# Hybrid pooling and convolution token mixer block with squared-ReLU MLP

A Trainium2 kernel in Tile, and a series of changes to it. Each change is traced through the code, then its result is given.

The kernel normalises the input with its meta tokens, runs a pooling branch and a convolution branch with sigmoid gates, projects and adds the residual, then applies an MLP with squared ReLU. Weights stream through three `raw` buffers, joined by two tiles of `big` in the MLP tail; ScalarE and VectorE split each chunk into a high and a low part, and TensorE adds up hi·hi, hi·lo and lo·hi products in six `acc` and two `misc` PSUM banks. At the start, `keep_warm` writes `idle`, `rows_to_columns` turns loaded vectors into columns of `vecs`, `meta_tokens` fills the first columns of `u`, and a loop over `k` mixes `x_tile`, `pieces_to` and `mm3`. The MLP tail is ordered by a `Plan` that simulates engine clocks and emits the work by start time. The scheduler derives all semaphores from tile accesses and gives a slot at a tile's first write.

## The inputs

The reference program's inputs, by name, type and shape:

~~~text
x: float32 [1, 256, 2048]
meta: float32 [16, 2048]
g_pre_mix: float32 [1, 2048]
w_in: float32 [1, 2048, 7168]
w_pool_grp: float32 [1, 4, 256, 256]
pool_scale: float32 [1, 1024]
w_pool_out: float32 [1, 1024, 2048]
w_dw: float32 [1, 31, 1024]
b_dw: float32 [1, 1024]
conv_ln_g: float32 [1, 1024]
conv_ln_b: float32 [1, 1024]
w_conv_out: float32 [1, 1024, 2048]
w_o: float32 [1, 2048, 2048]
g_post_mix: float32 [1, 2048]
g_pre_mlp: float32 [1, 2048]
w_up: float32 [1, 2048, 8192]
w_down: float32 [1, 8192, 2048]
g_post_mlp: float32 [1, 2048]
~~~

## The kernel

This version passes the check below. Parts that the changes do not touch are left out, as marked.

~~~python
from contextlib import ExitStack
import concourse.bass as bass
import concourse.tile as tile
from concourse import mybir
from concourse.masks import make_identity
from concourse._compat import with_exitstack
F32 = mybir.dt.float32
F32R = mybir.dt.float32r
AF = mybir.ActivationFunctionType
ALU = mybir.AluOpType
PSUM = bass.MemoryType.PSUM
P = 128
CK = 4
CW = 512
RMS_EPS = 1e-6
LN_EPS = 1e-5
class Plan:
    HOP = 0.15
    FIXED = ("PE", "SP")
    def __init__(self):
        self.work = []
        self.writer = {}
        self.readers = {}
# ... lines 24 to 40 left out
    def order(self):
# ... lines 42 to 51 left out
        for i in reversed(range(n)):
            _, cost, _, _, late = self.work[i]
            for a in after[i]:
                due[i] = min(due[i], due[a] - cost - late - self.HOP)
        missing = [len(w[3]) for w in self.work]
        free_at = [0.0] * n
        clock = {w[0]: 0.0 for w in self.work}
        queue = {e: [i for i in range(n) if self.work[i][0] == e] for e in clock}
        start = [0.0] * n
        def begin(i):
            return max(clock[self.work[i][0]], free_at[i])
        for _ in range(n):
            best = None
            for e, q in queue.items():
                can = [i for i in (q[:1] if e in self.FIXED else q) if not missing[i]]
                if not can:
                    continue
                first = min(begin(i) for i in can)
                i = min((i for i in can if begin(i) <= first + self.HOP), key=lambda i: (due[i], i))
                if best is None or begin(i) < begin(best):
                    best = i
            e, cost, _, _, late = self.work[best]
            start[best] = begin(best)
            clock[e] = start[best] + cost
            queue[e].remove(best)
            for a in after[best]:
                free_at[a] = max(free_at[a], clock[e] + late + self.HOP)
                missing[a] -= 1
        self.start = start
        return sorted(range(n), key=lambda i: (start[i], i))
    def emit(self):
        for i in self.order():
            self.work[i][2]()
@with_exitstack
def hybrid_block(ctx: ExitStack, tc: tile.TileContext, ins: dict, out: bass.AP):
# ... lines 87 to 89 left out
    T, D = x.shape
    M = meta.shape[0]
    L = M + T
    NT = T // P
    KD = D // P
    w_in = ins["w_in"][0]
    w_grp = ins["w_pool_grp"][0]
    NG, GD, _ = w_grp.shape
# ... lines 98 to 103 left out
    TAPS, CC = w_dw.shape
    PW = NG * GD
    KP = PW // P
    KC = CC // P
    FF = w_up.shape[1]
    PAD = TAPS - 1 - M
    assert PAD >= 0 and KP == KC == 8
    const = ctx.enter_context(tc.tile_pool(name="const", bufs=1))
    big = ctx.enter_context(tc.tile_pool(name="big", bufs=1))
    raws = ctx.enter_context(tc.tile_pool(name="raws", bufs=3))
    parts = ctx.enter_context(tc.tile_pool(name="parts", bufs=1))
    tmp = ctx.enter_context(tc.tile_pool(name="tmp", bufs=2))
    psA = ctx.enter_context(tc.tile_pool(name="psA", bufs=6, space=PSUM))
    psB = ctx.enter_context(tc.tile_pool(name="psB", bufs=2, space=PSUM))
    def f32(ap):
        return ap.bitcast(F32)
    def acc_tile(name):
        return psA.tile([P, CW], F32, tag="acc", name=name)
    def misc_tile(name):
        return psB.tile([P, CW], F32, tag="misc", name=name)
# ... lines 124 to 126 left out
    LATER = (0, None)
    FETCH = (0, late)
    credit = {"us": 0.0}
    def flush(n=0):
        while len(late) > n:
            late.pop(0)()
    def drain(us=None):
        credit["us"] += us or 0.0
        while pending and (us is None or credit["us"] >= pending[0][0]):
# ... lines 136 to 145 left out
            elif f is None and us is not None:
                break
        credit["us"] = min(credit["us"], pending[0][0]) if pending else 0.0
    def columns(w, k0, nk, c0, shape=(CK, CW)):
        ck, cw = shape
        return [(w[(k0 + kc) * P:(k0 + kc + ck) * P, c0:c0 + cw]
                 .rearrange("(k p) c -> p k c", p=P), shape) for kc in range(0, nk, ck)]
    NB = D // CW
    G0 = PW + 2 * CC
    HALF = (2 * CK, CW // 2)
    HALF_CW = CW // 2
# ... lines 157 to 172 left out
    PF = 2 * CW
    NP = FF // PF
    standing_chunks.update(range(len(stream), len(stream) + NB + 2))
    stream += columns(w_up, 0, KD, 0)
    stream += columns(w_up, 0, KD, CW, HALF)
    FIRST = KD // HALF[0]
    opened = []
    at = {"n": 0}
    LINE = 16
    PLACES = {n: (2, 1) for n in standing_chunks}
    KEYS = [f"{tag}{b}" for tag in ("lo", "hi") for b in range(3)]
    ready = {}
    def part_room(key, name):
        return parts.tile([P, CK * CW + 3 * LINE], F32R, tag=key, name=name)
    for key in KEYS:
        ready[key] = part_room(key, f"{key[:2]}_{key[2]}")
    def part_tile(tag, n):
        key = f"{tag}{n % 3}"
        room = ready.pop(key) if key in ready else part_room(key, f"{tag}_{n}")
        place = PLACES.get(n, (1, 1))[("hi", "lo").index(tag)]
        shift = (place - 1 - 3 * KEYS.index(key)) % 4 * LINE
        return room[:, shift:shift + CK * CW]
    def open_chunk(queues=(nc.sync,) * 4):
        n = at["n"]
        at["n"] += 1
        src, (rows, width) = stream[n]
        raw = raws.tile([P, CK * CW], F32, tag="raw", name=f"raw_{n}")
        if n in spare:
            both = big.tile([P, 2, CK * CW], F32R, tag=spare[n], name=f"parts_{n}")
            hi, lo = both[:, 0, :], both[:, 1, :]
        else:
            hi, lo = part_tile("hi", n), part_tile("lo", n)
        raw, hi, lo = (t.rearrange("p (k c) -> p k c", k=rows) for t in (raw, hi, lo))
        pieces = rows if n < FIRST + 1 else 1
        k = rows // pieces
        loads = 4 if n < FIRST else 1
        for i in range(loads):
            sl = slice(i * rows // loads, (i + 1) * rows // loads)
            queues[i].dma_start(raw[:, sl, :], src[:, sl, :])
        def high(sl):
            nc.scalar.copy(hi[:, sl, :], raw[:, sl, :])
        def low(sl):
            nc.vector.tensor_sub(lo[:, sl, :], raw[:, sl, :], f32(hi[:, sl, :]))
        def piece(i):
            def f():
                sl = slice(i * k, (i + 1) * k)
                high(sl)
                low(sl)
            return f
        todo = [piece(i) for i in range(pieces)]
        if n in spare:
            todo = [lambda: high(slice(0, rows)), lambda: low(slice(0, rows))]
        opened.append((hi, lo, todo))
    def split_pieces(c):
        while opened[c][2]:
            opened[c][2].pop(0)()
    def fetch(ahead=2):
        for c in range(ahead + 1):
            if c == len(opened) and at["n"] < len(stream):
                open_chunk()
            if c < len(opened):
                split_pieces(c)
        flush()
        return opened.pop(0)[:2]
    ident = const.tile([P, P], F32, name="ident")
    make_identity(nc, ident)
    ones = const.tile([P, P], F32, name="ones")
    nc.gpsimd.memset(ones, 1.0)
    warm = const.tile([P, 1], F32, name="warm")
    def warm_up(func):
        nc.scalar.activation(warm, ones[:, 0:1], func)
    const.tile([P, 3 * LINE], F32, name="shift")
    x_in = big.tile([P, NT, D], F32, tag="k8", bufs=2, name="x_in")
    m_in = big.tile([M, D], F32, tag="a", name="m_in")
    xv = x.rearrange("(t p) d -> p t d", p=P)
    XB = D // CW
# ... lines 249 to 252 left out
    vecs = const.tile([P, n_cols], F32, name="vecs")
    def load_rows(queue, *names):
        rows = tmp.tile([48, P], F32, tag="g", name=f"rows_{names[0]}")
        n = 0
        for name in names:
            v = ins[name][0].rearrange("(k p) -> k p", p=P)
            queue.dma_start(rows[n:n + v.shape[0], :], v)
            n += v.shape[0]
        return rows, n, names[0]
    def rows_to_columns(rows, n, name):
        pv = misc_tile(f"pv_{name}")
        nc.tensor.transpose(pv[:, :n], rows[:n, :], ident[:n, :n])
        nc.vector.tensor_copy(vecs[:, cols[name]:cols[name] + n], pv[:, :n])
    def col(name, k):
        return vecs[:, cols[name] + k:cols[name] + k + 1]
    def load_x(queue, b, ts=slice(0, NT)):
        sl = slice(b * CW, (b + 1) * CW)
        queue.dma_start(x_in[:, ts, sl], xv[:, ts, sl])
    nc.sync.dma_start(m_in, meta)
    pre_rows = load_rows(nc.scalar, "g_pre_mix")
    for t, queue in enumerate((nc.sync, nc.scalar)):
        load_x(queue, 0, slice(t, t + 1))
    open_chunk((nc.scalar, nc.sync, nc.sync, nc.sync))
    load_x(nc.scalar, 1)
    load_x(nc.sync, 2)
    open_chunk()
    load_x(nc.sync, 3)
    other_rows = load_rows(nc.gpsimd, "pool_scale", "b_dw", "conv_ln_g", "conv_ln_b", "g_pre_mlp")
    taps_in = big.tile([TAPS, CC], F32, tag="c", name="taps_in")
    nc.gpsimd.dma_start(taps_in, w_dw)
    ssq = const.tile([P, NT + 1, XB], F32, name="ssq")
    nc.gpsimd.memset(ssq, 1.0)
    warm_up(AF.Sqrt)
    idle = misc_tile("idle")
    def keep_warm(n):
        for _ in range(n):
            nc.tensor.transpose(idle[:, :P], ident, ident)
    keep_warm(14)
    rows_to_columns(*pre_rows)
    u = big.tile([P, KD, 2, -(-L // (4 * LINE)) * 4 * LINE], F32R, tag="um", name="u")[:, :, :, :L]
    def meta_tokens():
        pt = misc_tile("xm")[:, :KD * M].rearrange("p (k m) -> p k m", k=KD)
        for k in range(KD):
            nc.tensor.transpose(pt[:, k, :], m_in[:, k * P:(k + 1) * P], ident[:M, :M])
        mg = tmp.tile([P, KD, M], F32, tag="v", bufs=5, name="mg")
        g = vecs[:, cols["g_pre_mix"]:cols["g_pre_mix"] + KD]
        nc.vector.tensor_mul(mg, pt, g[:, :, None].broadcast_to([P, KD, M]))
        nc.scalar.copy(u[:, :, 0, :M], mg)
        nc.vector.tensor_sub(u[:, :, 1, :M], mg, f32(u[:, :, 0, :M]))
    meta_tokens()
    keep_warm(2)
    def x_tile(k):
        pt = acc_tile(f"xt_{k}")[:, :T]
        sl = slice(k * P, (k + 1) * P)
        for t in range(NT):
            nc.tensor.transpose(pt[:, t * P:(t + 1) * P], x_in[:, t, sl], ident)
        nc.scalar.activation(u[:, k, 0, M:], pt, AF.Copy, scale=col("g_pre_mix", k))
        nc.vector.scalar_tensor_tensor(
            u[:, k, 1, M:], pt, col("g_pre_mix", k), f32(u[:, k, 0, M:]),
            op0=ALU.mult, op1=ALU.subtract)
    def sq_tile(b, t):
        sl = slice(b * CW, (b + 1) * CW)
        junk = tmp.tile([P, CW], F32, tag="junk", bufs=1, name=f"sqx_{b}_{t}")
        src, n = (x_in[:, t, sl], P) if t < NT else (m_in[:, sl], M)
        nc.scalar.activation(junk[:n, :], src, AF.Square, accum_out=ssq[:n, t, b:b + 1])
    def rsqrt(r, q, var):
        nc.vector.reciprocal(r, q)
        nc.vector.tensor_mul(q, r, r)
        nc.vector.tensor_mul(q, q, var)
        nc.vector.tensor_scalar(q, q, -0.5, 1.5, op0=ALU.mult, op1=ALU.add)
        nc.vector.tensor_mul(r, r, q)
    rb = const.tile([P, L], F32, name="rb")
    sc = {}
    def scale_roots():
        tot = tmp.tile([P, NT + 1], F32, tag="tot", name="tot0")
        nc.vector.reduce_sum(tot, ssq, axis=mybir.AxisListType.X)
        nc.vector.tensor_scalar(tot, tot, 1.0 / D, RMS_EPS, op0=ALU.mult, op1=ALU.add)
        sc["r"] = r = const.tile([P, NT + 1], F32, name="r_in")
        q = tmp.tile([P, NT + 1], F32, tag="rs", bufs=1, name="rs_q_in")
# ... lines 332 to 335 left out
        for t in range(NT + 1):
            n = P if t < NT else M
            dg = tmp.tile([P, P], F32, tag="v", bufs=5, name=f"diag_{t}")
            nc.vector.tensor_scalar_mul(dg[:n, :n], ident[:n, :n], r[:n, t:t + 1])
            sc["diag"].append(dg)
    def scale_rows():
        pb = misc_tile("pb")
        for t, lo_, n in [(NT, 0, M)] + [(t, M + t * P, P) for t in range(NT)]:
            nc.tensor.matmul(pb[:, lo_:lo_ + n], ones[:n, :], sc["diag"][t][:n, :n],
                             start=True, stop=True)
        nc.vector.tensor_copy(rb, pb[:, :L])
    def mm3(acc, hi, lo, act, k, cs, first, last):
        off = act.shape[3] - acc.shape[1]
        for n, (w, a) in enumerate(((hi, 0), (hi, 1), (lo, 0))):
            nc.tensor.matmul(acc, w[:, k[0], cs], act[:, k[1], a, off:],
                             start=first and n == 0, stop=last and n == 2)
    def mm2_high(acc, hi, act, k, cs, start, ts=slice(0, T), stop=False):
        off = act.shape[3] - T
        nc.tensor.matmul(acc.rearrange("p (a t) -> p a t", a=2)[:, :, ts], hi[:, k[0], cs],
                         act[:, k[1], :, off + ts.start:off + ts.stop], start=start, stop=stop,
                         skip_group_check=True)
    def mm2_low(acc, lo, act, k, cs, stop=False):
        off = act.shape[3] - T
        nc.tensor.matmul(acc[:, :T], lo[:, k[0], cs], act[:, k[1], 0, off:],
                         start=False, stop=stop, skip_group_check=True)
    def mm2(acc, hi, lo, act, k, cs, first, last):
        mm2_high(acc, hi, act, k, cs, first, stop=last)
        mm2_low(acc, lo, act, k, cs, stop=last)
    def acc_tiles(name, n=CW // P):
        return [acc_tile(f"acc_{name}_{j}") for j in range(n)]
    def project(act, nk, evac, name, mm=mm2, width=CW, shape=HALF, fill=0.0):
        ck, cw = shape
        accs = [acc[:, :width] for acc in acc_tiles(name, cw // P)]
        for kc in range(nk // ck):
            hi, lo = fetch()
            for j, acc in enumerate(accs):
                for k in range(ck):
                    kk = kc * ck + k
                    mm(acc, hi, lo, act, (k, kk), slice(j * P, (j + 1) * P), kk == 0, kk == nk - 1)
                if kc == nk // ck - 1:
                    flush(1)
# ... lines 377 to 379 left out
    def halves(acc, name):
        t = tmp.tile([P, T], F32, tag="v", bufs=5, name=f"half_{name}")
        nc.scalar.copy(t, acc[:, :T])
        s = tmp.tile([P, T], F32, tag="v", bufs=5, name=f"sum_{name}")
        nc.vector.tensor_add(s, t, acc[:, T:])
        return s
    def split(dst, k, src):
        def f():
            nc.scalar.copy(dst[:, k, 0, :], src)
            nc.vector.tensor_sub(dst[:, k, 1, :], src, f32(dst[:, k, 0, :]))
        late.append(f)
    taps = const.tile([P, KC, TAPS], F32, name="taps")
    conv = {}
    gv = []
    def conv_tile(q):
        def first():
            nc.scalar.activation(conv["c"][:, q, :], conv["a"][:, q, 0:T], AF.Identity,
                                 scale=taps[:, q, 0:1], bias=col("b_dw", q))
        def tap(i):
            def f():
                c = conv["c"][:, q, :]
                nc.vector.scalar_tensor_tensor(c, conv["a"][:, q, i:i + T], taps[:, q, i:i + 1],
                                               c, op0=ALU.mult, op1=ALU.add)
            return f
        return [(0, first)] + [(0.39, tap(i)) for i in range(1, TAPS)]
    def evac_v(j, acc):
        v = tmp.tile([P, L], F32, tag="v", bufs=5, name=f"v_{j}")
        nc.vector.tensor_mul(v, acc[:, :L], rb)
        gv.append(v)
    def evac_g(j0):
        def f(j, acc):
            q = j0 + j
            g = tmp.tile([P, L], F32, tag="g", name=f"g_{q}")
            nc.vector.tensor_mul(g, acc[:, :L], rb)
            def gated():
                nc.scalar.activation(g, g, AF.Sigmoid)
                nc.vector.tensor_mul(conv["a"][:, q, PAD:], gv.pop(0), g)
                pending.extend(conv_tile(q))
            late.append(gated)
        return f
    def pieces_to(n):
        while first["split"] < min(n, (FIRST + 1) * HALF[0]):
            c = first["split"] // HALF[0]
            if c == at["n"]:
                open_chunk()
            opened[c][2].pop(0)()
            first["split"] += 1
    first = {"split": 0}
    accs = [acc[:, :L] for acc in acc_tiles("v0", HALF_CW // P)]
    squares = [(b, t) for b in range(XB) for t in range(NT + 1)]
    LEAD = 4
    for k in range(-LEAD, KD):
        if k < 0:
            x_tile(k + LEAD)
        pieces_to(k + LEAD + 1 + max(k, 0) * 8 // KD)
        if k < 0:
            continue
        if k >= HALF[0] and k % 2:
            sq_tile(*squares.pop(0))
        for j, acc in enumerate(accs):
            mm3(acc, *opened[k // HALF[0]][:2], u, (k % HALF[0], k), slice(j * P, (j + 1) * P),
                k == 0, k == KD - 1)
        if k % 2:
            for kx in range(k + LEAD - 1, min(k + LEAD + 1, KD)):
                x_tile(kx)
    del opened[:FIRST]
    def after_first():
        scale_rows()
        for j, acc in enumerate(accs):
            evac_v(j, acc)
    def tap_columns():
        rows_to_columns(*other_rows)
        pt = misc_tile("taps_t")
        for q in range(KC):
            nc.tensor.transpose(pt[:, q * 32:q * 32 + TAPS], taps_in[:, q * P:(q + 1) * P],
                                ident[:TAPS, :TAPS])
        nc.vector.tensor_copy(
            taps, pt[:, :KC * 32].rearrange("p (q t) -> p q t", t=32)[:, :, :TAPS])
        conv["a"] = big.tile([P, KC, PAD + L], F32, tag="a", name="a")
        nc.gpsimd.memset(conv["a"][:, :, :PAD], 0.0)
        conv["c"] = big.tile([P, KC, T], F32, tag="c", name="c")
    def first_g(j, acc):
        pending.append((0, lambda: evac_g(0)(j, acc)))
    def square_item(s_):
        return (0, lambda: sq_tile(*s_))
# ... lines 465 to 471 left out
    z = big.tile([P, KP, L], F32, tag="s1", name="z")
    GK = GD // P
    def evac_z(j0):
        def f(j, acc):
            nc.vector.tensor_mul(z[:, j0 + j, :], acc[:, :L], rb)
        return f
    for h in range(PW // HALF_CW):
        project(u, KD, evac_z(h * HALF_CW // P), f"z{h}", mm=mm3, width=L, fill=2.5)
    d = big.tile([P, KP, 2, T], F32R, tag="k8", bufs=2, name="d")
    sums = big.tile([P, 2 * KP - GK, L], F32, tag="k8", bufs=2, name="sums")
    def level(g):
        return (sums[:, g * GK:KP, :], sums[:, KP + (g - 1) * GK:, :])[g % 2]
    def pool_items(g):
        w = 1 << g
        src = level(g - 1)[:, GK:, :] if g else z
        dst = level(g)
        lo_ = 2 * w - 1
        q0 = g * GK
        box = {}
        def add(q):
            def f():
                nc.vector.tensor_add(dst[:, q:q + GK, lo_:], src[:, q:q + GK, lo_:],
                                     src[:, q:q + GK, lo_ - w:L - w])
            return f
        def diff():
            box["dm"] = dm = tmp.tile([P, GK, T], F32, tag="junk", bufs=1, name=f"dm_{g}")
# ... lines 498 to 501 left out
        def low():
            nc.vector.tensor_sub(d[:, q0:q0 + GK, 1, :], box["dm"], f32(d[:, q0:q0 + GK, 0, :]))
# ... lines 504 to 507 left out
    ln = {}
    def sum_items(key, dst, src):
        def add4():
            nc.vector.tensor_add(dst()[:, 0:4, :], src()[:, 0:4, :], src()[:, 4:8, :])
        def add2():
            nc.vector.tensor_add(dst()[:, 0:2, :], dst()[:, 0:2, :], dst()[:, 2:4, :])
            nc.vector.tensor_add(dst()[:, 0, :], dst()[:, 0, :], dst()[:, 1, :])
        def across():
            ln[key] = ps = misc_tile(f"cs_{key}")
            nc.tensor.matmul(ps[:, :T], ones, dst()[:, 0, :], start=True, stop=True)
        return [(1.1, add4), (1.0, add2), LATER, (0, across)]
    def ln_start():
        ln["sq"] = big.tile([P, KC, T], F32, tag="a", name="sq")
    def ln_mean():
        ln["mean"] = mean = tmp.tile([P, T], F32, tag="v", bufs=5, name="mean")
        nc.vector.tensor_scalar_mul(mean, ln["m"][:, :T], 1.0 / CC)
    QW = 4
    def wide(ap):
        return ap[:, None, :].broadcast_to([P, QW, T])
    def ln_center(q):
        def f():
            c = conv["c"][:, q:q + QW, :]
            nc.vector.tensor_sub(c, c, wide(ln["mean"]))
            late.append(lambda: nc.scalar.activation(ln["sq"][:, q:q + QW, :], c, AF.Square))
        return f
    def ln_root():
        ln["var"], ln["r"], ln["q"] = (
            tmp.tile([P, T], F32, tag="v", bufs=5, name=f"ln_{n}") for n in ("var", "r", "q"))
        nc.vector.tensor_scalar(ln["var"], ln["v"][:, :T], 1.0 / CC, LN_EPS,
                                op0=ALU.mult, op1=ALU.add)
        def root():
            nc.scalar.activation(ln["q"], ln["var"], AF.Sqrt)
            warm_up(AF.Sigmoid)
        late.append(root)
    def ln_newton():
        rsqrt(ln["r"], ln["q"], ln["var"])
# ... lines 544 to 547 left out
    def block_t(acc, hi, lo, act, kc, nk, t, ks=range(CK)):
        ts_ = slice(t * P, (t + 1) * P)
        for k in ks:
            kk = kc * CK + k
# ... lines 552 to 574 left out
    def project_t_two(act, nk, accs, two, t):
        for i, (hi, lo) in enumerate(two):
            block_t(accs[t], hi, lo, act, nk // CK - 2 + i, nk, t)
    sg = [None, None]
    def block(n):
        return slice(n * CW, (n + 1) * CW)
    def u_of(k):
        return u[:, k, :, M:]
    def evac_gate(b, n):
        def f(t, acc):
            late.append(lambda: nc.scalar.activation(sg[b][:, t, block(n)], acc, AF.Sigmoid,
                                                     scale=sc["r"][:, t:t + 1]))
        return f
    for b in range(2):
        sg[b] = big.tile([P, NT, D], F32, tag=f"s{b}", name=f"sg{b}")
        for n in range(NB):
            project_t(u_of, KD, evac_gate(b, n), f"gate{b}{n}", fill=2.5)
    y = big.tile([P, KP, 2, T], F32R, tag="k8", bufs=2, name="y")
    hi, lo = fetch()
    for g in range(NG):
        for j in range(GK):
            q = g * GK + j
            acc = (acc_tile if q < KP - 2 else misc_tile)(f"acc_grp_{q}")[:, :T]
            for k in range(GK):
                mm3(acc, hi, lo, d, (g * GK + k, g * GK + k), slice(j * P, (j + 1) * P),
                    k == 0, k == GK - 1)
            nc.scalar.activation(y[:, q, 0, :], acc, AF.Copy, scale=col("pool_scale", q))
# ... lines 602 to 604 left out
    def ln_out():
        ln["out"] = big.tile([P, KC, 2, T], F32R, tag="k8", bufs=2, name="s_act")
# ... lines 607 to 618 left out
        def swish():
            nc.vector.tensor_mul(c, c, sig)
            late.append(lambda: nc.scalar.copy(ln["out"][:, q0:q0 + QW, 0, :], c))
        def low():
            nc.vector.tensor_sub(ln["out"][:, q0:q0 + QW, 1, :], c,
                                 f32(ln["out"][:, q0:q0 + QW, 0, :]))
        return [(1.1, f) for f in (normed, swish, low)]
    def ln_act():
        a_, b_ = ln_items(0), ln_items(QW)
        pending[0:0] = [a_[0], b_[0], FETCH, a_[1], b_[1], FETCH, a_[2], b_[2]]
    pending += [(0, ln_out), (0, ln_act)]
    def evac_pool(n):
        def f(t, acc):
            nc.vector.tensor_mul(sg[0][:, t, block(n)], acc, sg[0][:, t, block(n)])
        return f
    def y_of(k):
        return y[:, k, :, :]
# ... lines 636 to 639 left out
    m = big.tile([P, LINE + KD * 2 * T], F32R, tag="um", name="m")[:, LINE:].rearrange(
        "p (k a t) -> p k a t", k=KD, a=2)
    def to_features(n, t, mt):
        def f():
            pt = misc_tile(f"mt_{n}_{t}").rearrange("p (k c) -> p k c", k=CK)
            for i in range(CK):
                nc.tensor.transpose(pt[:, i, :], mt[:, i * P:(i + 1) * P], ident)
            dst = m[:, n * CK:(n + 1) * CK, :, t * P:(t + 1) * P]
            nc.scalar.copy(dst[:, :, 0, :], pt)
            nc.vector.tensor_sub(dst[:, :, 1, :], pt, f32(dst[:, :, 0, :]))
        return f
    def evac_conv(n):
        def f(t, acc):
            mt = mts[:, (n * NT + t) % (CC // CW * 2), :]
            nc.vector.tensor_mul(mt, acc, sg[1][:, t, block(n)])
            nc.vector.tensor_add(mt, mt, sg[0][:, t, block(n)])
            blocks.append(to_features(n, t, mt))
        return f
    def s_act_of(k):
        return ln["out"][:, k, :, :]
    mts = big.tile([P, CC // CW * 2, CW], F32, tag="c", name="mts")
# ... lines 661 to 666 left out
    h1 = big.tile([P, NT, D], F32, tag="k8", bufs=2, name="h1")
    nc.gpsimd.dma_start(h1, xv)
    g_mix = big.tile([P, D], F32, tag="a", name="g_mix")
    nc.gpsimd.dma_start(g_mix, ins["g_post_mix"].broadcast_to([P, D]))
    og = big.tile([P, NT, D], F32, tag="k8", bufs=2, name="og")
    class Norm:
        def __init__(self, name):
            self.ssq = const.tile([P, NT, NB], F32, name=f"ssq_{name}")
            self.v, self.q, self.r = (const.tile([P, NT, 1], F32, name=f"{n}_{name}")
                                      for n in "vqr")
        def start(self, t):
            nc.vector.reduce_sum(self.v[:, t], self.ssq[:, t, :NB - 1], axis=mybir.AxisListType.X)
            nc.vector.tensor_scalar(self.v[:, t], self.v[:, t], 1.0 / D, RMS_EPS,
                                    op0=ALU.mult, op1=ALU.add)
        def steps(self, t, last=None):
            v, q, r = self.v[:, t], self.q[:, t], self.r[:, t]
            def root():
                nc.vector.scalar_tensor_tensor(v, self.ssq[:, t, NB - 1:] if last is None else last,
                                               1.0 / D, v, op0=ALU.mult, op1=ALU.add)
                nc.scalar.activation(q, v, AF.Sqrt)
            def newton1():
                nc.vector.reciprocal(r, q)
                nc.vector.scalar_tensor_tensor(q, r, v, r, op0=ALU.mult, op1=ALU.mult)
            def newton2():
                nc.vector.tensor_scalar(q, q, -0.5, 1.5, op0=ALU.mult, op1=ALU.add)
                nc.vector.tensor_mul(r, r, q)
            return root, newton1, newton2
        def finish(self, t):
            for f in self.steps(t):
                f()
    norm1 = Norm("mix")
    norm3 = Norm("mlp")
    def square_of(src, norm, t, n, scale=1.0):
        junk = tmp.tile([P, CW], F32, tag="junk", bufs=1, name=f"sq_{norm}_{n}_{t}")
        nc.scalar.activation(junk, src, AF.Square, scale=scale, accum_out=norm[:, t, n:n + 1])
    def last_factor(dst, acc, n):
        nc.vector.tensor_mul(dst, acc, g_mix[:, block(n)])
    def evac_o(n):
        def f(t, acc):
            square_of(acc, norm1.ssq, t, n)
            last_factor(og[:, t, block(n)], acc, n)
            if n == NB - 2:
                norm1.start(t)
        return f
    def residual(t, n):
        nc.vector.scalar_tensor_tensor(
            h1[:, t, block(n)], og[:, t, block(n)], norm1.r[:, t], h1[:, t, block(n)],
            op0=ALU.mult, op1=ALU.add)
    def m_of(k):
        return m[:, k, :, :]
# ... lines 717 to 719 left out
    def u2_tiles(t0, n, k0, nk):
        pt = misc_tile(f"ht_{t0}_{k0}").rearrange("p (k c) -> p k c", k=nk)
        for i in range(nk):
            for t in range(n):
                nc.tensor.transpose(pt[:, i, t * P:(t + 1) * P],
                                    h1[:, t0 + t, (k0 + i) * P:(k0 + i + 1) * P], ident)
        sl = slice(t0 * P, (t0 + n) * P)
        def high():
            for i in range(nk):
                nc.scalar.activation(u2[:, k0 + i, 0, sl], pt[:, i, :], AF.Copy,
                                     scale=col("g_pre_mlp", k0 + i))
        def low(i):
            nc.vector.scalar_tensor_tensor(
                u2[:, k0 + i, 1, sl], pt[:, i, :], col("g_pre_mlp", k0 + i),
                f32(u2[:, k0 + i, 0, sl]), op0=ALU.mult, op1=ALU.subtract)
        return high, low
    assert NT == 2 and NB == 4 and CK == 4
    last_o = acc_tiles("o_last", NT)
    two = project_t_but_two(m_of, KD, last_o)
    while len(opened) < 3:
        open_chunk()
    split_pieces(1)
    split_pieces(0)
    opened[2][2].pop(0)()
    project_t_two(m_of, KD, last_o, two, 0)
    def last_block(t):
        last_factor(og[:, t, block(NB - 1)], last_o[t], NB - 1)
# ... lines 747 to 751 left out
    def both(parts):
        high, low = parts
        high()
        for i in range(CK):
            low(i)
# ... lines 757 to 775 left out
    def up_high(kc, t):
        for k in range(CK):
            for j, acc in enumerate(accs):
                kk = kc * CK + k
                mm2_high(acc, ups[kc][0], u2, (k, kk), slice(j * P, (j + 1) * P),
                         t == 0 and kk == 0, slice(t * P, (t + 1) * P))
    def up_low(kc):
        for k in range(CK):
            for j, acc in enumerate(accs):
                mm2_low(acc, ups[kc][1], u2, (k, kc * CK + k), slice(j * P, (j + 1) * P))
    up_high(0, 0)
    both(u2_tiles(0, 1, 2 * CK, CK))
# ... lines 788 to 802 left out
    up_low(1)
    open_chunk()
    split_pieces(0)
    for k0 in (3 * CK, 3 * CK + 2):
# ... lines 807 to 816 left out
    KH = PF // (2 * P)
    forms = []
    for b in range(2):
        room = big.tile([P, b * LINE + KD * T], F32R, tag=f"s{b}", name=f"forms_{b}")
        forms.append(room[:, b * LINE:].rearrange("p (f k a t) -> p f k a t", f=4, k=KH, a=2))
    F_raw = big.tile([P, 2 * NT * D // 2], F32, tag="k8", bufs=2, name="F_raw")
    F = F_raw[:, :NT * D // 2].rearrange("p (t n c) -> p t n c", t=NT, n=2)
    Q = F_raw[:, NT * D // 2:].rearrange("p (f k t) -> p f k t", f=4, k=KH)
# ... lines 825 to 827 left out
    for b, tag in enumerate("ac"):
        room_of[b] = big.tile([P, CK * CW], F32, tag=tag, name=f"raw_{tag}")
    for b in range(3):
        room_of[2 + b] = raws.tile([P, CK * CW], F32, tag="raw", name=f"raw_m{b}")
    banks = {"u0": acc_tile("bank_u0"), "u1": acc_tile("bank_u1")}
    for j in range(4):
        banks[f"x{j // 2}{j % 2}"] = accs[j]
    banks["a"] = misc_tile("bank_a")
    banks["b"] = misc_tile("bank_b")
    ov = out[0].rearrange("(t p) d -> p t d", p=P)
    plan = Plan()
    FIRST_PIECE = "U1a0 U1a1 U1b0 R U1b1 P1 X1 X3"
    PIECE = "U1a0 U1a1 P1 X1 U1b0 U1b1 X3"
    NEXT = "U0a0+ P5 X2 P6 X4 P7 U0a1+ P3 U0b0+ P2 U0b1+ P4"
    LAST_PIECE = "U1a0 U1a1 Y1 U1b0 U1b1 X1 Y3 Y2 Y4 X2 X3 X4"
    steps = []
    for i in range(NP):
        text = (FIRST_PIECE + " " + NEXT if i == 0 else
                PIECE + " " + NEXT if i < NP - 1 else LAST_PIECE)
        steps += [(s[:-1], i + 1) if s[-1] == "+" else (s, i) for s in text.split()]
    products = [s for s in steps if s[0] != "R"]
    RAW_OF = {"P1": "B11", "P5": "B11", "P6": "B11", "P4": "B11", "P3": "B22", "P7": "B12",
              "P2": "B21"}
    SUM_FOR = {"P5": ("B11", "B12"), "P6": ("B11", "B22"), "P7": ("B12", "B22"),
               "P4": ("B11", "B21")}
    AT = {"B11": (0, 0), "B12": (0, 1), "B21": (1, 0), "B22": (1, 1),
          "Y1": (0, 0), "Y2": (1, 0), "Y3": (0, 1), "Y4": (1, 1),
          "X1": (0, 2), "X2": (1, 2), "X3": (0, 3), "X4": (1, 3)}
    def source(what, i):
        if what[0] == "U":
            h, pr, c = int(what[1]), "ab".index(what[2]), int(what[3])
            return columns(w_up, c * HALF[0], HALF[0], i * PF + h * CW + pr * HALF_CW, HALF)[0]
        h, n = AT[what]
        return columns(w_down, (i * 2 + h) * KH, KH, n * CW)[0]
    def raw_of(s, i):
        return (RAW_OF.get(s, s), i)
# ... lines 864 to 878 left out
    def load(r):
        src, (rows, width) = source(*r)
        room = room_at[r] = free_rooms.pop(0)
        plan.add("SP", 3.2, lambda: nc.sync.dma_start(
            room_of[room].rearrange("p (k c) -> p k c", k=rows), src),
            writes=(f"raw{room}",), late=2.0)
    def loads():
        while to_load and free_rooms:
            load(to_load.pop(0))
# ... lines 888 to 891 left out
    def weights(m_):
        while uses and uses[0][0] <= m_:
            done = len(last_use_order) - len(uses)
            _, what, raws_ = uses.pop(0)
            rooms = [room_at[r] for r in raws_]
            names = [f"raw{r}" for r in rooms]
            if what == "sum":
                a_, b_ = (room_of[r][:, :CK * CW] for r in rooms)
                plan.add("DVE", 2.29, lambda: nc.vector.tensor_add(a_, a_, b_),
                         reads=names, writes=names[:1])
            else:
                box = split_at[m_] = {}
                raw = room_of[rooms[0]][:, :CK * CW]
                n, q = first_n + m_, (first_n + m_) % 3
                if products[m_][0][0] == "U":
                    PLACES[n] = (2, 1)
                rows, width = HALF if products[m_][0][0] == "U" else (CK, CW)
                def high():
                    box["flat"] = part_tile("hi", n)
                    nc.scalar.copy(box["flat"], raw)
                    box["hi"] = box["flat"].rearrange("p (k c) -> p k c", k=rows)
                def low():
                    lo = part_tile("lo", n)
                    nc.vector.tensor_sub(lo, raw, f32(box["flat"]))
                    box["lo"] = lo.rearrange("p (k c) -> p k c", k=rows)
                plan.add("ACT", 1.91, high, reads=names, writes=(f"hi{q}",))
                plan.add("DVE", 2.29, low, reads=names + [f"hi{q}"], writes=(f"lo{q}",))
            for r in raws_:
                if last_use[r] == done:
                    free_rooms.append(room_at[r])
            loads()
    last_use_order = list(uses)
    ssq2 = const.tile([P, NT, NB], F32, name="ssq2")
    r2 = const.tile([P, NT], F32, name="r2")
    box2 = {}
    def square_h1(t, n):
        return lambda: square_of(h1[:, t, block(n)], ssq2, t, n)
    def mean2():
        box2["v"] = v = tmp.tile([P, NT], F32, tag="tot", name="tot2")
        nc.vector.reduce_sum(v, ssq2, axis=mybir.AxisListType.X)
        nc.vector.tensor_scalar(v, v, 1.0 / D, RMS_EPS, op0=ALU.mult, op1=ALU.add)
    def root2():
        box2["q"] = tmp.tile([P, NT], F32, tag="rs", bufs=1, name="rs_q_2")
        nc.scalar.activation(box2["q"], box2["v"], AF.Sqrt)
    def diag2():
        rsqrt(r2, box2["q"], box2["v"])
        box2["diag"] = []
        for t in range(NT):
            dg = tmp.tile([P, P], F32, tag="g", name=f"diag2_{t}")
            nc.vector.tensor_scalar_mul(dg, ident, r2[:, t:t + 1])
            box2["diag"].append(dg)
    def rows2():
        for t in range(NT):
            nc.tensor.matmul(banks["b"][:, t * P:(t + 1) * P], ones, box2["diag"][t],
                             start=True, stop=True)
    def up_pair(h, pr, i, accs, acc_names, s_name, s_tile):
        box = {}
        def half(j):
            def f():
                box[j] = tmp.tile([P, T], F32, tag="v", bufs=5, name=f"half_{h}{pr}{j}_{i}")
                nc.scalar.copy(box[j], accs[j][:, :T])
            return f
        def total(j):
            def f():
                if j == 0:
                    box["s"] = s_tile().rearrange("p (j t) -> p j t", j=2)
                nc.vector.tensor_add(box["s"][:, j, :], box[j], accs[j][:, T:])
            return f
# ... lines 960 to 963 left out
        if "rb" in plan.writer:
            relu_squared(*rest)
        else:
            unscaled.append(rest)
    unscaled = []
    def relu_squared(h, pr, i, s_name, box):
        ks = slice(2 * pr, 2 * pr + 2)
        G = forms[h]
        def relu():
            s = box["s"]
            nc.vector.scalar_tensor_tensor(s, s, 0.0, rb[:, None, :T].broadcast_to([P, 2, T]),
                                           op0=ALU.max, op1=ALU.mult)
        plan.add("DVE", 0.75, relu, reads=(s_name, "rb"), writes=(s_name,))
        def square():
            nc.scalar.activation(box["s"], box["s"], AF.Square)
        def a_(f):
            return box["s"][:, :, f * P:(f + 1) * P]
        def q_(f):
            return Q[:, f, ks, :]
        A = f"A{h}{pr}"
# ... lines 984 to 997 left out
        def dst(part):
            return G[:, A1:A2 + 1, ks, part, :]
        def src():
            return box["s"].rearrange("p j (f t) -> p f j t", f=2)
        plan.add("ACT", 0.68, lambda: nc.scalar.copy(dst(0), src()), reads=(s_name,), writes=(A,))
        plan.add("DVE", 0.70, lambda: nc.vector.tensor_sub(dst(1), src(), f32(dst(0))),
                 reads=(s_name, A), writes=(A + "l",))
        if i == NP - 1:
# ... lines 1006 to 1012 left out
    def split_form(b, f, name, q, q_name):
        G = forms[b]
# ... lines 1015 to 1027 left out
    def act_names(h, f):
        if f in (A1, A2):
            return [f"A{h}{pr}{l}" for pr in range(2) for l in ("", "l")]
        name = {(0, S3): "S3", (0, S1): "S1", (1, S2): "S2", (1, S4): "S4"}[h, f]
        return [name, name + "l"]
    def down(acc, box, h, f, start, stop, cs=slice(0, CW)):
        for k in range(KH):
            for n, (a_, w_) in enumerate(((0, "hi"), (0, "lo"), (1, "hi"))):
                nc.tensor.matmul(acc, forms[h][:, f, k, a_, :], box[w_][:, k, cs],
                                 start=start and k == 0 and n == 0,
                                 stop=stop and k == KH - 1 and n == 2, skip_group_check=True)
    FORM = {"P1": (0, A1), "P2": (1, A1), "P3": (1, S4), "P4": (1, A2), "P5": (0, S1),
            "P6": (1, S2), "P7": (0, S3)}
    BANK = {"P1": "a", "P6": "a", "P7": "a", "P4": "a", "P5": "b", "P3": "b", "P2": "b"}
    OPENS = ("P1", "P5", "P2")
    GIVES = {"P1": (0, 0, 1, True), "P2": (0, 0, 1, False), "P3": (0, 1, 1, False),
# ... lines 1044 to 1048 left out
        def f():
            if i == 0 and first_:
                nc.vector.tensor_scalar_mul(dst, bank, float(sign))
            else:
                (nc.vector.tensor_add if sign > 0 else nc.vector.tensor_sub)(dst, dst, bank)
        plan.add("DVE", 0.69, f, reads=(BANK[s], name), writes=(name,))
    def half_names(m_):
        q = (first_n + m_) % 3
        return [f"hi{q}", f"lo{q}"]
# ... lines 1058 to 1061 left out
            def f(j=j):
                for k in range(HALF[0]):
                    kk = c * HALF[0] + k
                    mm2(pair[j], split_at[m_]["hi"], split_at[m_]["lo"], u2, (k, kk),
                        slice(j * P, (j + 1) * P), kk == 0, kk == KD - 1)
# ... lines 1067 to 1077 left out
    LAST_BANK = {(0, 0): "a", (0, 1): "b", (1, 0): "u0", (1, 1): "u1"}
# ... lines 1079 to 1089 left out
    def product_block(m_, s, i):
        h, f = FORM[s]
        plan.add("PE", 2.72, lambda: down(banks[BANK[s]], split_at[m_], h, f, s in OPENS, True),
                 reads=half_names(m_) + act_names(h, f), writes=(BANK[s],))
        give(s, i)
# ... lines 1095 to 1139 left out
    def tokens_of(t, n):
        return (F[:, t, n, :], f"F{2 * t + n}") if n < 2 else (banks[f"x{n - 2}{t}"], f"x{n - 2}{t}")
    def dst_of(t, c0, c1):
        half_, room = c0 // (D // 2), (F, Fx)
        c0, c1 = c0 - half_ * D // 2, c1 - half_ * D // 2
        return room[half_][:, t].rearrange("p n c -> p (n c)")[:, c0:c1]
    def sum_of_squares(t, n):
        src, name = tokens_of(t, n)
        plan.add("ACT", 0.92, lambda: square_of(src, norm3.ssq, t, n), reads=(name,),
                 writes=("junk", f"ssq{t}{n}"))
    def times_g(t, n):
        src, name = tokens_of(t, n)
        plan.add("DVE", 0.69, lambda: nc.vector.tensor_mul(
            dst_of(t, n * CW, (n + 1) * CW), src, g_mlp[:, block(n)]),
            reads=(name, f"raw{room_g}"), writes=(f"out{t}{n}", name if n < 2 else f"raw{room_f}"))
    def before_last(t):
        sum_of_squares(t, NB - 2)
        times_g(t, NB - 2)
        plan.add("DVE", 0.4, lambda: norm3.start(t),
                 reads=[f"ssq{t}{n}" for n in range(NB - 1)], writes=(f"v{t}",))
# ... lines 1160 to 1165 left out
    def finish_down(t, cuts):
        for n, (c0, c1) in enumerate(zip(cuts, cuts[1:])):
            dst = dst_of(t, c0, c1)
            def f(dst=dst, c0=c0, c1=c1, queue=(nc.sync, nc.scalar)[n % 2]):
                nc.vector.scalar_tensor_tensor(dst, dst, norm3.r[:, t], h1[:, t, c0:c1],
                                               op0=ALU.mult, op1=ALU.add)
                queue.dma_start(ov[:, t, c0:c1], dst)
            plan.add("DVE", 0.7, f, reads=[f"out{t}{b}" for b in range(c0 // CW, (c1 - 1) // CW + 1)]
                     + [f"r{t}"])
    def last_of(w, s, t):
        h, n = AT[s]
        name, f = f"x{n - 2}{t}", (A1, A2)[t]
        plan.add("PE", 2.72, lambda: down(banks[name], split_at[w], h, f, False, h == 1),
                 reads=half_names(w) + act_names(h, f), writes=(name,))
# ... lines 1180 to 1190 left out
    last_ssq = const.tile([P, 2], F32, name="last_ssq")
    for e, cs in enumerate(col_halves):
# ... lines 1193 to 1197 left out
        def half_done(e=e, cs=cs):
            s_ = tmp.tile([P, HALF_CW], F32, tag="v", bufs=5, name=f"last_{e}")
            nc.vector.tensor_add(s_, Fx[:, 1, 1, cs], banks["ab"[e]][:, cs])
            junk = tmp.tile([P, CW], F32, tag="junk", bufs=1, name=f"sq_last_{e}")
# ... lines 1202 to 1215 left out
_INS = ["x", "meta", "g_pre_mix", "w_in", "w_pool_grp", "pool_scale", "w_pool_out", "w_dw",
        "b_dw", "conv_ln_g", "conv_ln_b", "w_conv_out", "w_o", "g_post_mix", "g_pre_mlp",
        "w_up", "w_down", "g_post_mlp"]
def kernel(**inputs):
# ... lines 1220 to 1224 left out
    for name in _INS:
        a = _np.ascontiguousarray(inputs[name])
        arrays[f"in_{name}_dram"] = a
        args[name] = nc.dram_tensor(f"in_{name}_dram", a.shape, mybir.dt.from_np(a.dtype),
                                    kind="ExternalInput").ap()
    out = nc.dram_tensor("out_0_dram", inputs["x"].shape, F32, kind="ExternalOutput").ap()
# ... lines 1231 to 1235 left out
~~~

## The check

Each version is built for the chip and then run in the instruction-level simulator with its race detector on. The run must end, and the outputs must be finite and agree with the reference within bounds. A version can fail by a data race (a PSUM bank conflict among them), a semaphore race, a deadlock, NaN or inf, wrong values, a read of memory that it has not written, or a refusal by the build. The simulator fills memory that was never written with NaN and refuses most reads of bytes that still belong to an earlier tile. Tile gives a tile its slot at its first write; tiles of one tag take their slots in the order in which the code first writes them, while other ready work may be reordered; a deadlock over slots is found when the kernel is built.

## Change 1, to the kernel above

~~~diff
--- before.py
+++ after.py
@@ -192,7 +192,7 @@
         place = PLACES.get(n, (1, 1))[("hi", "lo").index(tag)]
         shift = (place - 1 - 3 * KEYS.index(key)) % 4 * LINE
         return room[:, shift:shift + CK * CW]
-    def open_chunk(queues=(nc.sync,) * 4):
+    def open_chunk(first=((2, nc.sync),) * 4):
         n = at["n"]
         at["n"] += 1
         src, (rows, width) = stream[n]
@@ -205,10 +205,11 @@
         raw, hi, lo = (t.rearrange("p (k c) -> p k c", k=rows) for t in (raw, hi, lo))
         pieces = rows if n < FIRST + 1 else 1
         k = rows // pieces
-        loads = 4 if n < FIRST else 1
-        for i in range(loads):
-            sl = slice(i * rows // loads, (i + 1) * rows // loads)
-            queues[i].dma_start(raw[:, sl, :], src[:, sl, :])
+        i = 0
+        for n_, queue in first if n < FIRST else ((rows, nc.sync),):
+            sl = slice(i, i + n_)
+            queue.dma_start(raw[:, sl, :], src[:, sl, :])
+            i += n_
         def high(sl):
             nc.scalar.copy(hi[:, sl, :], raw[:, sl, :])
         def low(sl):
@@ -272,7 +273,7 @@
     pre_rows = load_rows(nc.scalar, "g_pre_mix")
     for t, queue in enumerate((nc.sync, nc.scalar)):
         load_x(queue, 0, slice(t, t + 1))
-    open_chunk((nc.scalar, nc.sync, nc.sync, nc.sync))
+    open_chunk(((1, nc.scalar), (1, nc.sync), (2, nc.sync), (2, nc.sync), (2, nc.sync)))
     load_x(nc.scalar, 1)
     load_x(nc.sync, 2)
     open_chunk()
@@ -287,20 +288,20 @@
     def keep_warm(n):
         for _ in range(n):
             nc.tensor.transpose(idle[:, :P], ident, ident)
-    keep_warm(14)
-    rows_to_columns(*pre_rows)
+    keep_warm(8)
     u = big.tile([P, KD, 2, -(-L // (4 * LINE)) * 4 * LINE], F32R, tag="um", name="u")[:, :, :, :L]
     def meta_tokens():
-        pt = misc_tile("xm")[:, :KD * M].rearrange("p (k m) -> p k m", k=KD)
+        pt = acc_tile("xm")[:, :KD * M].rearrange("p (k m) -> p k m", k=KD)
         for k in range(KD):
             nc.tensor.transpose(pt[:, k, :], m_in[:, k * P:(k + 1) * P], ident[:M, :M])
+        rows_to_columns(*pre_rows)
         mg = tmp.tile([P, KD, M], F32, tag="v", bufs=5, name="mg")
         g = vecs[:, cols["g_pre_mix"]:cols["g_pre_mix"] + KD]
         nc.vector.tensor_mul(mg, pt, g[:, :, None].broadcast_to([P, KD, M]))
         nc.scalar.copy(u[:, :, 0, :M], mg)
         nc.vector.tensor_sub(u[:, :, 1, :M], mg, f32(u[:, :, 0, :M]))
     meta_tokens()
-    keep_warm(2)
+    keep_warm(4)
     def x_tile(k):
         pt = acc_tile(f"xt_{k}")[:, :T]
         sl = slice(k * P, (k + 1) * P)
@@ -431,7 +432,7 @@
     for k in range(-LEAD, KD):
         if k < 0:
             x_tile(k + LEAD)
-        pieces_to(k + LEAD + 1 + max(k, 0) * 8 // KD)
+        pieces_to(min(k + LEAD + 1, KD) + 2 * max(k - KD + LEAD + 1, 0))
         if k < 0:
             continue
         if k >= HALF[0] and k % 2:
~~~

The change gives `open_chunk` row counts per queue, moves `xm` to `acc_tile` and `rows_to_columns(*pre_rows)` into `meta_tokens`, and alters the `keep_warm` counts and the `pieces_to` schedule. Two things are to be checked: whether the row counts in `first` cover every row of `raw` once in the first `FIRST` chunks, and whether `pieces_to` splits each piece before `mm3` reads it and ends with all pieces split.

`assert NT == 2 and NB == 4 and CK == 4` gives D = 2048 and `KD` = 16, so `FIRST = KD // HALF[0]` is 2 and `mm3` indexes eight rows per chunk. The default `((2, nc.sync),) * 4` moves rows 0-1, 2-3, 4-5 and 6-7. The first call moves 1 + 1 + 2 + 2 + 2 = 8 rows, with `i` advancing by `n_` each time. From chunk 2 on, one load takes all `rows`. Every row is written once.

`pieces_to` is asked for min(k + 5, 16) + 2·max(k − 11, 0). `mm3` at `k` reads piece k and needs k + 1 pieces; min(k + 5, 16) is never below that for k up to 15. The count is 16 at k = 11, then 18, 20, 22 and 24, which is `(FIRST + 1) * HALF[0]`. The third chunk opens at k = 12 with the third `raw` slot free.

In `misc`, `idle` and `pv` use both slots, since `xm` is now an `acc` tile. The copy from `pv` therefore runs, `mg` reads `xm`, and its `acc` slot returns.

Verdict: it passes the check.

Result: the version passed the check.

## Change 2, to the kernel above

~~~diff
--- before.py
+++ after.py
@@ -287,13 +287,13 @@
     def keep_warm(n):
         for _ in range(n):
             nc.tensor.transpose(idle[:, :P], ident, ident)
-    keep_warm(14)
-    rows_to_columns(*pre_rows)
+    keep_warm(8)
     u = big.tile([P, KD, 2, -(-L // (4 * LINE)) * 4 * LINE], F32R, tag="um", name="u")[:, :, :, :L]
     def meta_tokens():
-        pt = misc_tile("xm")[:, :KD * M].rearrange("p (k m) -> p k m", k=KD)
+        pt = acc_tile("xm")[:, :KD * M].rearrange("p (k m) -> p k m", k=KD)
         for k in range(KD):
             nc.tensor.transpose(pt[:, k, :], m_in[:, k * P:(k + 1) * P], ident[:M, :M])
+        rows_to_columns(*pre_rows)
         mg = tmp.tile([P, KD, M], F32, tag="v", bufs=5, name="mg")
         g = vecs[:, cols["g_pre_mix"]:cols["g_pre_mix"] + KD]
         nc.vector.tensor_mul(mg, pt, g[:, :, None].broadcast_to([P, KD, M]))
~~~

The change takes `xm` from `acc_tile`, moves `rows_to_columns(*pre_rows)` into `meta_tokens` after the transposes into `xm`, and shortens the first `keep_warm`. Two things are to be checked: whether `xm` gives back its `acc` slot in time for the `xt_` tiles and `accs` within six buffers, and whether the `g_pre_mix` columns of `vecs` are written before `mg` and `x_tile` read them.

Tag `acc` has six slots, and its first writes now run `xm`, `xt_0` to `xt_3`, then the two `accs` at k = 0. That is seven tiles, so the last waits for one release. `xm` is read by the multiply into `mg`, and each `xt_` tile by one ScalarE activation and one VectorE operation into `u`. These reads need `vecs` and `u`, and none needs `accs`, so slots return. Afterwards `accs` hold two slots and the other four serve `xt_4` to `xt_15`.

The copy `nc.vector.tensor_copy(vecs[:, cols[name]:cols[name] + n], pv[:, :n])` is reached from `meta_tokens` before `mg`, and `x_tile` is first called after `meta_tokens()`. The tracked read-after-write on `vecs` makes both readers wait for it.

For that copy `pv` needs a `misc` slot. `idle` holds one of the two until `keep_warm(2)`, and `xm` no longer uses this tag, so `pv` takes the second at once. Its transpose needs only `rows` and `ident`. The copy runs, `mg` runs, and `xm` is released.

Verdict: it passes the check.

Result: the version passed the check.

## Change 3, on top of change 1

~~~diff
--- before.py
+++ after.py
@@ -288,13 +288,13 @@
     def keep_warm(n):
         for _ in range(n):
             nc.tensor.transpose(idle[:, :P], ident, ident)
-    keep_warm(8)
+    keep_warm(14)
+    rows_to_columns(*pre_rows)
     u = big.tile([P, KD, 2, -(-L // (4 * LINE)) * 4 * LINE], F32R, tag="um", name="u")[:, :, :, :L]
     def meta_tokens():
-        pt = acc_tile("xm")[:, :KD * M].rearrange("p (k m) -> p k m", k=KD)
+        pt = misc_tile("xm")[:, :KD * M].rearrange("p (k m) -> p k m", k=KD)
         for k in range(KD):
             nc.tensor.transpose(pt[:, k, :], m_in[:, k * P:(k + 1) * P], ident[:M, :M])
-        rows_to_columns(*pre_rows)
         mg = tmp.tile([P, KD, M], F32, tag="v", bufs=5, name="mg")
         g = vecs[:, cols["g_pre_mix"]:cols["g_pre_mix"] + KD]
         nc.vector.tensor_mul(mg, pt, g[:, :, None].broadcast_to([P, KD, M]))
~~~

The change puts `rows_to_columns(*pre_rows)` back before `meta_tokens`, takes `xm` from `misc_tile` again and sets the first `keep_warm` to 14. Two things are to be checked: whether `xm` can get a `misc` slot while `idle` is still to be written by `keep_warm(4)`, and whether the copy out of `pv` into `vecs` depends on nothing that comes after the first write of `xm`.

Tag `misc` has two slots, and its first writes come in the order `idle`, `pv`, `xm`. `idle` takes one in `keep_warm(14)` and keeps it through `keep_warm(4)`, which follows `meta_tokens()`. `pv` takes the second. Its one reader is the copy into `vecs`, and after that copy the slot goes to `xm`. So `xm` needs only the release of `pv`, and `idle` can stay where it is. `keep_warm(4)` writes into a slot that `idle` already owns and asks for no new one.

The transpose into `pv` reads `rows`, loaded by DMA from `g_pre_mix`, and `ident`. The copy reads `pv` and writes `vecs`. Neither touches `xm`, `m_in` or `mg`, and both stand in the code before the first transpose into `xm`. The chain `rows`, `pv`, `vecs` therefore ends by itself and frees the slot.

The multiply into `mg` then finds `xm` transposed and the `g_pre_mix` columns written, and it frees `xm` in turn. `acc` serves only the `xt_` tiles and `accs` here.

Verdict: it passes the check.

Result: the version passed the check.

## Change 4, on top of change 1

~~~diff
--- before.py
+++ after.py
@@ -432,7 +432,7 @@
     for k in range(-LEAD, KD):
         if k < 0:
             x_tile(k + LEAD)
-        pieces_to(min(k + LEAD + 1, KD) + 2 * max(k - KD + LEAD + 1, 0))
+        pieces_to(k + LEAD + 1 + max(k, 0) * 8 // KD)
         if k < 0:
             continue
         if k >= HALF[0] and k % 2:
~~~

The change replaces the argument of `pieces_to` in the first loop by `k + LEAD + 1 + max(k, 0) * 8 // KD`, so that pieces are split at a different pace. Two things are to be checked: whether every piece of `hi` and `lo` is split before the `mm3` that reads it, and whether the third chunk can be opened at its new point with free `raw`, `hi` and `lo` slots.

With `LEAD` = 4 and `KD` = 16 the argument is k + 5 + k // 2 for k from 0, and k + 5 below that. `mm3` at `k` reads piece k and needs k + 1 pieces split; the call stands before `mm3` in the same turn and asks for at least k + 5, capped at `(FIRST + 1) * HALF[0]` = 24. Tile tracking orders each matmul after the copy and the subtraction of its piece. At k = 13 the count is 18 + 6 = 24, so every piece is split when `del opened[:FIRST]` runs.

At k = 7 the count is 15 and at k = 8 it is 17. Piece 16 gives `c` = 2, equal to `at["n"]` after two earlier calls, so `open_chunk()` runs there. `raws` has three buffers, and `raw_0` and `raw_1` use two, so `raw_2` has a free one. `part_tile` takes keys `hi2` and `lo2`, which chunks 0 and 1 do not use, from `ready`.

Its load with `n` = 2 is one DMA of all `rows` on `nc.sync`, into a slot that no earlier tile holds.

Verdict: it passes the check.

Result: the version passed the check.

## Change 5, on top of change 1

~~~diff
--- before.py
+++ after.py
@@ -291,7 +291,7 @@
     keep_warm(8)
     u = big.tile([P, KD, 2, -(-L // (4 * LINE)) * 4 * LINE], F32R, tag="um", name="u")[:, :, :, :L]
     def meta_tokens():
-        pt = acc_tile("xm")[:, :KD * M].rearrange("p (k m) -> p k m", k=KD)
+        pt = misc_tile("xm")[:, :KD * M].rearrange("p (k m) -> p k m", k=KD)
         for k in range(KD):
             nc.tensor.transpose(pt[:, k, :], m_in[:, k * P:(k + 1) * P], ident[:M, :M])
         rows_to_columns(*pre_rows)
~~~

The change takes `xm` from `misc_tile` instead of `acc_tile`, with `rows_to_columns(*pre_rows)` still called between its transposes and the multiply into `mg`. Two things are to be checked: whether the `g_pre_mix` columns of `vecs` are written before `mg` reads them, and whether `pv` can get one of the two `misc` slots while `xm` awaits its read and `idle` awaits `keep_warm(4)`.

`rows_to_columns(*pre_rows)` stands in `meta_tokens` before the multiply into `mg`. Its copy writes the `g_pre_mix` columns of `vecs`, and `g` in the multiply names those same columns. The tracked read-after-write makes `mg` wait for the copy, so the order of write and read is right.

Tag `misc` has `bufs=2`, and its first writes now come in the order `idle`, `xm`, `pv`. `keep_warm(8)` gives `idle` one slot, and the transposes of `m_in` give `xm` the other. `pv` then finds 2 of 2 taken.

`xm` is released after the multiply into `mg`; this waits for the copy out of `pv`, and the copy waits for the transpose that has no slot. `idle` is released after `keep_warm(4)`, which stands after `meta_tokens()`. The kernel enters `tc.manual_schedule()`, under which each engine issues its instructions in the order in which the code wrote them, so these four transposes are behind the blocked one. Each holder waits for `pv` and `pv` waits for a holder: the build ends in a deadlock.

Verdict: it deadlocks.

Result: the version deadlocked.

~~~text
DeadlockException: Deadlock detected!
Tile pv_g_pre_mix_153 (needed by I-154, InstMatmult from kernel.py::265) is waiting for a slot of tag 'misc' of pool 'psB' (bufs=2); all of that tag's slots are held by idle_126, xm_136.
Tile a_662 (needed by I-663, InstMemset from kernel.py::460) is waiting for a slot of tag 'a' (without tag= or offset=, a tile's tag is its name) of pool 'big' (bufs=1); all of that tag's slots are held by m_in_94.
Tile raw_3_404 (needed by I-407, InstDMACopy from kernel.py::211) is waiting for a slot of tag 'raw' of pool 'raws' (bufs=3); all of that tag's slots are held by raw_0_101, raw_1_109, raw_2_356.
If the tiles on a line above must be live at the same time, raise bufs= for their tag or give some of them another tag.
  line 1232, in kernel: with tile.TileContext(nc) as tc:
~~~

## Change 6, to the kernel above

~~~diff
--- before.py
+++ after.py
@@ -287,8 +287,7 @@
     def keep_warm(n):
         for _ in range(n):
             nc.tensor.transpose(idle[:, :P], ident, ident)
-    keep_warm(14)
-    rows_to_columns(*pre_rows)
+    keep_warm(8)
     u = big.tile([P, KD, 2, -(-L // (4 * LINE)) * 4 * LINE], F32R, tag="um", name="u")[:, :, :, :L]
     def meta_tokens():
         pt = misc_tile("xm")[:, :KD * M].rearrange("p (k m) -> p k m", k=KD)
~~~

The change shortens the first `keep_warm` from 14 to 8 and removes the call `rows_to_columns(*pre_rows)` that stood before `meta_tokens`. Two things are to be checked: whether the `g_pre_mix` columns of `vecs` are written before `mg` and `x_tile` read them, and whether `xm`, now the next `misc` tile after `idle`, has a slot of its own at its first transpose.

`pre_rows` is loaded by DMA into a `rows` tile, and the columns of `vecs` are filled by the copy in `rows_to_columns`. From `vecs = const.tile([P, n_cols], F32, name="vecs")` to the multiply into `mg` the code is printed in full, and the removed call was its one write to `vecs`. The call with `other_rows` stands in `tap_columns`, defined after the first loop, and starts at the column of `pool_scale`.

`meta_tokens` reads `vecs[:, cols["g_pre_mix"]:cols["g_pre_mix"] + KD]`, 16 columns, as `g`. With no writer before it the read has nothing to wait for, so `nc.vector.tensor_mul(mg, pt, ...)` takes bytes of `vecs` that were never written. `x_tile` would read the same columns through `col("g_pre_mix", k)`, but `mg` stands first in the code. On a chip, leftover bytes would scale all of `u`, so the harm is real.

The other place holds: `idle` has one `misc` slot and `xm` takes the second, 2 of 2, with no third tile between them. The failure is the read of unwritten `vecs`.

Verdict: it reads memory that it has not written, or goes out of bounds.

Result: the version read memory that it had not written, or went out of bounds.

~~~text
RuntimeError: Attempt to read data for sbuf tensor vecs_95 (id: 17) accessed memory that's uninitialized
~~~
